# A change to a kernel

A Trainium2 kernel in raw Bass. Each change is traced through the code before it is run; then its result is given, and at the end why.

## The inputs

From the reference program:

~~~python
D_MODEL = 1024
BATCH = 1
SEQ = 256
DEPTH = 2
HEAD_DIM = 64
MLA_HEADS = 6
MLA_NOPE = 64
MLA_ROPE = 32
MLA_V = 64
MLA_QK = MLA_NOPE + MLA_ROPE
Q_LORA = 256
KV_LORA = 128
SWA_HEADS = 6
SWA_KV_HEADS = 2
SWA_GROUP = SWA_HEADS // SWA_KV_HEADS
WINDOW = 128
SB_HEADS = 4
BLOCK = 128
NUM_BUCKETS = 32
MAX_DISTANCE = 128
D_FF = 2816
ROPE_THETA = 10000.0
EPS = 1e-6
MLA_WIDTH = MLA_HEADS * MLA_V
SWA_WIDTH = SWA_HEADS * HEAD_DIM
SB_WIDTH = SB_HEADS * HEAD_DIM
D_MIX = MLA_WIDTH + SWA_WIDTH + SB_WIDTH
IN_SIZES = (Q_LORA, KV_LORA, MLA_ROPE,
            SWA_HEADS * HEAD_DIM, SWA_KV_HEADS * HEAD_DIM, SWA_KV_HEADS * HEAD_DIM,
            3 * SB_HEADS * HEAD_DIM)
D_IN = Q_LORA + KV_LORA + MLA_ROPE + (SWA_HEADS + 2 * SWA_KV_HEADS) * HEAD_DIM + 3 * SB_HEADS * HEAD_DIM
RET_HEADS = D_MODEL // 128
RET_QK_DIM = 64
RET_V_DIM = 128
RET_QK = RET_HEADS * RET_QK_DIM
RET_V = RET_HEADS * RET_V_DIM
CHUNK = 128
ROPE_BASE = 10000.0
POOL_WINDOWS = (2, 4, 8, 16)
def setup_inputs(seed=0):
    out = dict(first_inputs(seed))
    for name, value in second_inputs(seed + 1).items():
        if name != "x":
            out[name + "_2"] = value
    return out
def setup_inputs(seed=0):
    import zlib
    import numpy as np
    out = dict(_drawn_inputs(seed))
    spreads = {}
    factors = {'q_a_norm': 4.73,
     'mla_q_norm': 5.117,
     'mla_k_norm': 5.285,
     'swa_q_norm': 4.613,
     'swa_k_norm': 5.065,
     'sinks': 8.0,
     'b_ada_2': 4.198,
     'norm1_2': 8.0,
     'pool_scale_2': 3.045,
     'norm2_2': 7.736,
     'final_norm_2': 2.843}
    for name, (base, spread) in spreads.items():
        noise = np.random.default_rng([zlib.crc32(name.encode()), seed]).standard_normal(out[name].shape)
        drawn = base * np.exp(spread * noise) if base else spread * noise
        out[name] = __import__('jax').numpy.asarray(drawn.astype(out[name].dtype))
    for name, factor in factors.items():
        out[name] = (out[name] * factor).astype(out[name].dtype)
    return out
~~~

## The kernel

This version passes the check below. Parts that the changes do not touch are left out, as marked.

~~~python
from contextlib import ExitStack
import math
import numpy as np
import concourse.bass as bass
from concourse import mybir
F32 = mybir.dt.float32
F32R = mybir.dt.float32r
I32 = mybir.dt.int32
BF16 = mybir.dt.bfloat16
ALU = mybir.AluOpType
ACT = mybir.ActivationFunctionType
AX = mybir.AxisListType.X
P = 128
SEQ = 256
NT = SEQ // P
D = 1024
KD = D // P
DFF = 2816
DEPTH = 2
EPS = 1e-6
MH, MQK, MNOPE, MROPE, MV = 6, 96, 64, 32, 64
QL, KVL = 256, 128
WH, WKV, HD = 6, 2, 64
# ... lines 24 to 30 left out
NBUCKET, MAXDIST = 32, 128
MASKED = -1e30
RH, RQK, RV = 8, 64, 128
POOLW = (2, 4, 8, 16)
D_IN2 = 2 * RH * RQK + 2 * RH * RV + 512 + 2 * D
SLOT = 1024
RING = 6
STRIPS = DFF // 256
UNITS_FFN = 4 * STRIPS + 2 * STRIPS
UNITS_MID1 = 16 + 2 + 2 + 8
UNITS_MID2 = 44 + 8 + 2 + 4 + 8
MOD_RING = 4
MOD_FIRST = [0, 9, 18, 24]
N_MOD = 30
# ... lines 45 to 52 left out
C_ID, C_TRI, C_ONES = 0, 128, 256
# ... lines 54 to 61 left out
A_T = 0
A_S = 3072
A_X = 4608
# ... lines 65 to 78 left out
def bucket_thresholds():
    n = np.arange(0, MAXDIST + 1)
    half = NBUCKET // 2
# ... lines 82 to 85 left out
def constants():
# ... lines 87 to 102 left out
    half = MROPE // 2
# ... lines 104 to 107 left out
    half = RQK // 2
# ... lines 109 to 126 left out
V_N1, V_N2, V_ON = V_NORMG + 48, V_NORMG + 64, V_NORMG + 80
# ... lines 128 to 133 stand in the diff
def build(nc, A, out):
    with ExitStack() as ctx:
        def sb(name, shape, dt=F32):
            return ctx.enter_context(nc.sbuf_tensor(name, shape, dt))
        sems = {}
        def S(name):
            if name not in sems:
                sems[name] = ctx.enter_context(nc.semaphore(name))
            return sems[name]
# ... lines 143 to 145 left out
        hhi = sb("hT_hi", [P, KD, SEQ], F32R)
        hlo = sb("hT_lo", [P, KD, SEQ], F32R)
        ahi = sb("actT_hi", [P, 2, SEQ], F32R)
        alo = sb("actT_lo", [P, 2, SEQ], F32R)
# ... lines 150 to 153 left out
        modc = sb("mod_cols", [P, 8 * N_MOD])
# ... lines 155 to 158 left out
        sink = sb("sinks_row", [P, WH])
        rope1 = sb("rope_first", [P, 2, NT, 16])
        stat = sb("stat", [P, 96])
# ... lines 162 to 167 stand in the diff
        arena = sb("arena", [P, A_END])
        bank = [ctx.enter_context(nc.psum_tensor(f"bank{i}", [P, 512], F32)) for i in range(8)]
# ... lines 170 to 174 left out
        ones_col = con[:, C_ONES:C_ONES + 1]
# ... lines 176 to 180 left out
        gate_b = ar(A_S, 1024)
        modw = ar(A_MOD, MOD_RING * D).rearrange("p (r n) -> p r n", r=MOD_RING)
        xn = ar(A_X, 2048).rearrange("p (t n) -> p t n", t=NT)
# ... lines 184 to 208 left out
        qkT2 = ar(A_T, 2048).rearrange("p (h n) -> p h n", h=8)
# ... lines 210 to 217 stand in the diff
                if blk == 0:
                    phases.append(("ffn", n, dict(f=2 * l, gu=A["w_ffn1_gu"][l], down=A["w_ffn1_down"][l], g=V_NORMG + 24 * l, mod=m0, half=0.5)))
                    n += UNITS_FFN
# ... lines 221 to 224 left out
                else:
# ... lines 226 to 228 left out
                    n += UNITS_FFN
        def copy_qk(copy, g):
            if g < 6:
# ... lines 232 to 237 stand in the diff
            sp.dma_start(con[:, :], A["con"]).then_inc(S("const_loaded"), 16)
            sp.dma_start(x[:, :, :], A["x"][0].rearrange("(t p) n -> p t n", p=P)).then_inc(S("x_loaded"), 16)
            def gu_pair(slot, wait, w, k0, col):
                sp.wait_ge(S("lo_done"), wait)
                for half in range(2):
                    src = w.rearrange("(k p) (s n) -> p k s n", p=P, s=2)[:, k0:k0 + 4, half, bass.ds(col, 256)]
                    dst = raw[:, slot:slot + 2, :].rearrange("p u (k s n) -> p (u k) s n", k=2, s=2)[:, :, half, :]
                    sp.dma_start(dst, src).then_inc(S(f"w_loaded{slot // 2}"), 16)
            def rows_pair(slot, wait, w, k0):
                sp.wait_ge(S("lo_done"), wait)
                for u in range(2):
                    src = w[bass.ds(k0 + u * P, P), :]
                    sp.dma_start(raw[:, slot + u, :], src).then_inc(S(f"w_loaded{slot // 2}"), 16)
# ... lines 251 to 253 left out
            def strip_pairs(n0, w, k_chunks, col, width):
                wv = w.rearrange("(k p) n -> p k n", p=P)
                for u in range(k_chunks // 2):
                    nn = n0 + u
                    if u % 2 == 0:
                        sp.wait_ge(S("lo_done"), nn - RING + 2)
                    dst = raw[:, nn % RING, 0:2 * width].rearrange("p (k n) -> p k n", k=2)
                    sp.dma_start(dst, wv[:, 2 * u:2 * u + 2, col:col + width]).then_inc(S(f"w_loaded{nn % RING // 2}"), 16)
            for kind, n0, a in phases:
# ... lines 263 to 271 left out
                elif kind == "mid1":
# ... lines 273 to 277 left out
                    sp.wait_ge(S("lo_done"), nn - RING + 2)
                    wv = A["w_uq"][l].rearrange("(k p) n -> p k n", p=P)
                    for u in range(2):
                        dst = raw[:, (nn + u) % RING, 0:576].rearrange("p (k n) -> p k n", k=2)
                        sp.dma_start(dst, wv[:, :, 288 * u:288 * (u + 1)]).then_inc(S(f"w_loaded{nn % RING // 2}"), 16)
                    nn = n0 + 18
                    sp.wait_ge(S("lo_done"), nn - RING + 2)
# ... lines 285 to 290 left out
                else:
# ... lines 292 to 298 left out
                    sp.wait_ge(S("lo_done"), nn - RING + 2)
# ... lines 300 to 305 left out
                        rows_pair(nn % RING, nn - RING + 2, A["w_pool_o_2"][l], P * k)
# ... lines 307 to 313 stand in the diff
            sp.wait_ge(S("out_stored"), 16)
        @block.gpsimd
        def _(pool):
            rows = ar(A_X, 3 * P).rearrange("p (t n) -> p t n", t=3)
            def vec_rows(tile, at, src, r):
                pool.dma_start(rows[at:at + r, tile, :], src).then_inc(S("rows_loaded"), 16)
# ... lines 320 to 332 left out
            def mod_load(w, k, col, slot, wait):
                need(pool, S("mod_used"), wait)
                pool.dma_start(modw[:, slot, :], w[k * P:(k + 1) * P, bass.ds(col, D)]).then_inc(S(f"mod_loaded{slot}"), 16)
            m = 0
            f = 0
# ... lines 338 to 344 stand in the diff
                            for q in range(KD):
                                mod_load(A[w[0]][w[1]], q, D * c, q % MOD_RING, 8 * c + q - MOD_RING + 1)
# ... lines 347 to 356 left out
        def _(act):
            seq = [0]
            def then(ins):
                seq[0] += 1
                ins.then_inc(S("act_step"), 1)
                act.wait_ge(S("act_step"), seq[0])
            def hi(slot, width, loaded, free):
                act.wait_ge(S(f"w_loaded{slot // 2}"), loaded)
                act.wait_ge(S("mm_done"), free)
                nc.scalar.activation(whi[:, slot, 0:width], raw[:, slot, 0:width], ACT.Copy).then_inc(S("hi_done"), 1)
            def hi_static(n, width):
                hi(n % RING, width, 32 * (n // RING), n - RING + 1)
# ... lines 369 to 385 left out
            r1 = rope1[:, :, :, :].rearrange("p a t n -> p (a t n)")
# ... lines 387 to 400 stand in the diff
                    act.wait_ge(S("hf_ready"), tr[0] + 1)
                    nc.scalar.activation(hhi[:, dst0 + c:dst0 + c + w // SEQ, :].rearrange("p k n -> p (k n)"),
                                         hf[:, tr[0] % 2, 0:w], ACT.Copy).then_inc(S("hhi_done"), 1)
                    tr[0] += 1
            ffn_n, x_n, o_n, mid1_n, mid2_n = [0], [0], [0], [0], [0]
            def gate_rows(half):
                x_n[0] += 1
                act.wait_ge(S("gate_rows"), x_n[0])
                for h in range(2):
                    ins = nc.scalar.activation(gate_b[:, 512 * h:512 * (h + 1)], bank[6 + h][:, :], ACT.Copy, scale=half)
                ins.then_inc(S("gate_ready"), 1)
            def rms_sqrt(name, ap):
                cnt[name] = cnt.get(name, 0) + 1
# ... lines 414 to 419 stand in the diff
                split_groups(0, KD)
                if kind == "ffn":
                    f = ffn_n[0]
                    ffn_n[0] += 1
                    def silu(j, end):
                        act.wait_ge(S("mm_done"), end)
# ... lines 426 to 428 left out
                    def act_hi(j, used):
                        act.wait_ge(S("actT_ready"), STRIPS * f + j + 1)
                        act.wait_ge(S("mm_done"), used)
                        nc.scalar.activation(ahi[:, :, :].rearrange("p k n -> p (k n)"), bank[ATB][:, :], ACT.Copy)\
                            .then_inc(S("ahi_done"), 1)
                    def units(c, i, lo_, hi_):
# ... lines 435 to 441 stand in the diff
                            c = n0 + 4 + 6 * s
                            units(c, i, 0, 4)
                            act_hi(2 * i + s, 12 * i + c)
                            units(c, i, 4, 6)
# ... lines 446 to 453 stand in the diff
                    mid1_n[0] += 1
                    if l > 0:
                        act.wait_ge(S("heads_normed"), l)
                        act.wait_ge(S("mix_ready"), l)
                        for dst, src in ((gq96[:, 0, :], "mla_q_norm"), (gq96[:, 1, :], "mla_k_norm"),
                                         (gw64[:, 0, :], "swa_q_norm"), (gw64[:, 1, :], "swa_k_norm"), (sink[:, :], "sinks")):
# ... lines 460 to 466 stand in the diff
                            nc.scalar.activation(proj[:, 0, 512 * (s - 1):512 * s], bank[2 * (s - 1)][:, :], ACT.Copy).then_inc(S("strip_copied0"), 1)
                    act.wait_ge(S("mm_done"), n0 + 16)
                    nc.scalar.activation(proj[:, 0, 1536:D_IN], bank[6][:, 0:D_IN - 1536], ACT.Copy).then_inc(S("strip_copied0"), 1)
# ... lines 470 to 479 left out
                    act.wait_ge(S("mm_done"), n0 + 20)
# ... lines 481 to 496 left out
                    for h in range(12):
# ... lines 498 to 504 left out
                        if h >= 1:
# ... lines 506 to 508 left out
                            nc.scalar.activation(pt_t[:, (h - 1) % 2, :], bank[2 + (h - 1) % 2][:, 0:384], ACT.Copy).then_inc(S("pt_copied"), 1)
# ... lines 510 to 512 left out
                    nc.scalar.activation(pt_t[:, 1, :], bank[3][:, 0:384], ACT.Copy).then_inc(S("pt_copied"), 1)
                    act.wait_ge(S("sink_diff"), m + 1)
                    nc.scalar.activation(esink, esink, ACT.Exp).then_inc(S("sink_exp"), 1)
                    for h in range(SH):
# ... lines 517 to 519 left out
                        then(nc.scalar.activation(pt_t[:, r, :], pt_t[:, r, :], ACT.Exp, scale=-1.0))
# ... lines 521 to 534 stand in the diff
                    def strip(s):
                        act.wait_ge(S("mm_done"), n0 + 4 * s + 4)
# ... lines 537 to 547 left out
                        else:
                            dst = {0: qk2[:, 0, 0:512], 1: qk2[:, 0, 512:1024], 2: v2[:, 0, 0:512], 3: v2[:, 0, 512:1024], 6: p2[:, 0, :]}[s]
                            nc.scalar.activation(dst, b[:, :], ACT.Copy).then_inc(S("strip2_copied0"), 1)
                    def split_strip(s):
                        for u in range(4):
                            hi_static(n0 + 4 * s + u, SLOT)
# ... lines 554 to 561 stand in the diff
                                act.wait_ge(S("qkT2_ready"), 4 * m + g + 1)
                                nc.scalar.activation(qkT2[:, 2 * g:2 * g + 2, :].rearrange("p h n -> p (h n)"), bank[6 + g % 2][:, :], ACT.Copy)\
# ... lines 564 to 580 left out
                    act.wait_ge(S("mm_done"), n0 + 52)
# ... lines 582 to 585 left out
                    hi_static(n0 + 52, 256)
                    hi_static(n0 + 53, 256)
# ... lines 588 to 597 stand in the diff
            V = nc.vector
            seq = [0]
            def then(ins):
                seq[0] += 1
                ins.then_inc(S("dve_step"), 1)
                dve.wait_ge(S("dve_step"), seq[0])
            def lo(slot, width, ready):
                dve.wait_ge(S("hi_done"), ready)
                V.tensor_tensor(wlo[:, slot, 0:width], raw[:, slot, 0:width], whi[:, slot, 0:width].bitcast(F32),
                                ALU.subtract).then_inc(S("lo_done"), 1)
            def lo_static(n, width):
                lo(n % RING, width, n + 1)
            V.memset(stat[:, 0:4], 0.0).then_inc(S("lo_done"), RING)
            V.memset(stat[:, 4:8], 0.0).then_inc(S("mm_done"), RING)
            V.memset(stat[:, 8:12], 0.0).then_inc(S("hi_done"), RING)
            V.memset(zero_hi[:, :].bitcast(F32), 0.0).then_inc(S("zero_ready"), 1)
            V.memset(relb1, 0.0).then_inc(S("zero_ready"), 1)
            def mod_unit(k, m, chunk, cond, first_free):
# ... lines 616 to 621 left out
                else:
                    dve.wait_ge(S("mod_used"), m)
                    V.scalar_tensor_tensor(modacc[:, :], w, sc, modacc[:, :], ALU.mult, ALU.add).then_inc(S("mod_used"), 1)
# ... lines 625 to 627 left out
            def mod_store(chunk):
                dve.wait_ge(S("mod_summed"), chunk + 1)
                at = bass.ds(8 * chunk, 8)
                V.tensor_tensor(modc[:, at], bank[MB][:, 0:8], vec[:, at], ALU.add).then_inc(S("mod_stored"), 1)
# ... lines 632 to 669 left out
            for q in range(6):
                need(dve, S("bias_summed"), q)
                q0, kb, c0 = (0, P, P)[q // 2], (0, 0, 1)[q // 2], 16 * (q % 2)
                V.tensor_tensor(reached, posf_q[:, q0:q0 + P].unsqueeze(1).broadcast_to([P, 16, P]),
                                posf_k[:, kb, c0:c0 + 16].unsqueeze(2).broadcast_to([P, 16, P]), ALU.is_ge).then_inc(S("reached"), 1)
# ... lines 675 to 687 left out
            tr, turned = [0], [0]
            cnt = {}
            def rope(tiles, cos, sin, heads, half, sem):
                tmp = ar(A_T, 4 * heads * half).rearrange("p (q h n) -> p q h n", q=4, h=heads)
# ... lines 692 to 710 left out
            def norm_stage(k):
                dve.wait_ge(S("ss_ready"), k)
                V.tensor_scalar(stat[:, 2:4], stat[:, 0:2], 1.0 / D, EPS, ALU.mult, ALU.add).then_inc(S("ms_ready"), 1)
# ... lines 714 to 721 stand in the diff
                        dve.wait_ge(S("tr_ready"), turned[0] + c // 2 + 1)
                    else:
# ... lines 724 to 730 stand in the diff
                        else:
                            ins = V.tensor_scalar(dst, src, scale[:, k:k + 1], shift[:, k:k + 1], ALU.mult, ALU.add)
                    ins.then_inc(S("hf_ready"), 1)
                def low(c):
                    g = tr[0] + c // 2
                    w = min(2, chunks - c) * SEQ
                    dve.wait_ge(S("hhi_done"), g + 1)
                    dve.wait_ge(S("hf_ready"), g + 1)
                    V.tensor_tensor(hlo[:, dst0 + c:dst0 + c + w // SEQ, :].rearrange("p k n -> p (k n)"), hf[:, g % 2, 0:w],
                                    hhi[:, dst0 + c:dst0 + c + w // SEQ, :].rearrange("p k n -> p (k n)").bitcast(F32),
                                    ALU.subtract).then_inc(S("hlo_done"), 1)
                for c in range(0, chunks, 2):
                    scaled(c)
                    if c >= 2:
                        low(c - 2)
                low(2 * ((chunks - 1) // 2))
                tr[0] += (chunks + 1) // 2
# ... lines 748 to 775 stand in the diff
                    before, in_loop = MOD_PLAN[f]
                    def cond_of(c):
                        return 0 if c < 18 else 1
                    def gated(j):
                        for t in range(NT):
                            dve.wait_ge(S("silu_done"), 2 * (STRIPS * f + j) + t + 1)
# ... lines 782 to 785 left out
                    def act_lo(j):
                        dve.wait_ge(S("ahi_done"), STRIPS * f + j + 1)
                        V.tensor_tensor(alo[:, :, :].rearrange("p k n -> p (k n)"), bank[ATB][:, :],
                                        ahi[:, :, :].rearrange("p k n -> p (k n)").bitcast(F32), ALU.subtract).then_inc(S("alo_done"), 1)
                    def units(c, i, lo_, hi_):
# ... lines 791 to 797 stand in the diff
                    if before is not None:
                        mod_store(before)
                    with dve.Fori(0, STRIPS // 2) as i:
# ... lines 801 to 814 left out
                elif kind == "mid1":
                    m = mid1_n[0]
                    l = a["l"]
# ... lines 818 to 824 stand in the diff
                            V.tensor_copy(proj[:, 1, 512 * (s - 1):512 * s], bank[2 * (s - 1) + 1][:, :]).then_inc(S("strip_copied1"), 1)
                    dve.wait_ge(S("mm_done"), n0 + 16)
# ... lines 827 to 836 left out
                    V.tensor_scalar(stat[:, 12:28], stat[:, 12:28], 1.0 / HD, EPS, ALU.mult, ALU.add).then_inc(S("lat_ms"), 1)
# ... lines 838 to 859 left out
                    dve.wait_ge(S("mm_done"), n0 + 20)
# ... lines 861 to 873 left out
                    V.tensor_scalar(stat[:, 32:56], stat[:, 32:56], 1.0 / MQK, EPS, ALU.mult, ALU.add).then_inc(S("head_ms"), 1)
# ... lines 875 to 893 left out
                    for h in range(12):
# ... lines 895 to 900 left out
                        scale = MQK ** -0.5 if h < MH else HD ** -0.5
# ... lines 902 to 917 left out
                    for h in range(SH):
# ... lines 919 to 934 left out
                        V.tensor_tensor(z, z, con[:, C_MASKA:C_MASKA + 384], ALU.add).then_inc(S("zs_ready"), 1)
                    dve.wait_ge(S("pv_done"), 16 * m + 16)
                    rs = rsum[:, 0:24].rearrange("p (h t) -> p t h", t=NT)
                    for t in range(NT):
                        b0, b1 = bank[4 + t], bank[6 + t]
                        V.tensor_tensor(mix[:, t, 0:512].rearrange("p (h n) -> p h n", n=64), b0[:, :].rearrange("p (h n) -> p h n", n=64),
                                        rs[:, t, 0:8].unsqueeze(2).broadcast_to([P, 8, 64]), ALU.mult)
                        V.tensor_tensor(mix[:, t, 512:768].rearrange("p (h n) -> p h n", n=64), b1[:, 0:256].rearrange("p (h n) -> p h n", n=64),
                                        rs[:, t, 8:12].unsqueeze(2).broadcast_to([P, 4, 64]), ALU.mult)
# ... lines 944 to 949 stand in the diff
                    V.tensor_reduce(ms[:, 1, :], sqm[:, :, 384:768], AX, ALU.add)
                    then(V.tensor_reduce(ms[:, 2, :], sqm[:, :, 768:1024], AX, ALU.add))
                    V.tensor_scalar(stat[:, 8:12], stat[:, 8:12], 1.0 / 384, EPS, ALU.mult, ALU.add)
                    V.tensor_scalar(stat[:, 12:14], stat[:, 12:14], 1.0 / 256, EPS, ALU.mult, ALU.add).then_inc(S("mix_ms"), 1)
                    rooted("mix_ms", stat[:, 8:14])
                    for t in range(NT):
                        for g, (c0, c1) in enumerate(((0, 384), (384, 768), (768, 1024))):
# ... lines 957 to 963 stand in the diff
                    m = mid2_n[0]
                    l = a["l"]
                    mid2_n[0] += 1
                    def split_strip(s):
                        for u in range(4):
                            lo_static(n0 + 4 * s + u, SLOT)
                    def strip(s):
                        if s in (0, 1, 2, 3, 6):
                            dve.wait_ge(S("mm_done"), n0 + 4 * s + 4)
# ... lines 973 to 980 stand in the diff
                            dve.wait_ge(S("strip2_copied1"), 5 * m + 2)
# ... lines 982 to 1005 left out
                    V.tensor_scalar(stat[:, 8:24], stat[:, 8:24], 1.0 / RV, EPS, ALU.mult, ALU.add).then_inc(S("ret_ms"), 1)
# ... lines 1007 to 1030 left out
                    dve.wait_ge(S("mm_done"), n0 + 52)
                    for t in range(NT):
                        for h in range(2):
                            c = slice(512 * h, 512 * (h + 1))
                            ins = V.tensor_tensor(gates[:, t, c], gates[:, t, c], bank[2 * t + h][:, :], ALU.mult)
                    ins.then_inc(S("ret_gated"), 1)
# ... lines 1037 to 1042 stand in the diff
                            c = slice(1024 + 512 * h, 1024 + 512 * (h + 1))
                            ins = V.tensor_tensor(gates[:, t, c], gates[:, t, c], bank[2 * t + h][:, :], ALU.mult)
# ... lines 1045 to 1051 stand in the diff
            norm_stage(k)
            dve.wait_ge(S("xn0_ready"), k)
            dve.wait_ge(S("xn1_ready"), k)
            dve.wait_ge(S("final_gain"), 16)
            V.tensor_tensor(xn, xn, gate_b.unsqueeze(1).broadcast_to([P, NT, D]), ALU.mult).then_inc(S("out_ready"), 1)
        @block.tensor
        def _(pe):
            T = nc.tensor
            def products(o, c, t, wh, wl, start, stop, hi_=hhi, lo_=hlo):
                sh, sl = hi_[:, c, P * t:P * (t + 1)], lo_[:, c, P * t:P * (t + 1)]
                T.matmul(o, sh, wh, start=start, stop=False)
                T.matmul(o, sh, wl, start=False, stop=False)
                return T.matmul(o, sl, wh, start=False, stop=stop)
            def strip_unit(slot, ready, u, last, banks, width, hi_=hhi, lo_=hlo):
                pe.wait_ge(S("lo_done"), ready)
                for k in range(2):
                    wh = whi[:, slot, k * width:(k + 1) * width]
                    wl = wlo[:, slot, k * width:(k + 1) * width]
# ... lines 1070 to 1082 stand in the diff
            rows = ar(A_X, 3 * P).rearrange("p (t n) -> p t n", t=3)
            for t in range(3):
                r = P if t < 2 else V_ROWS2
                T.transpose(bank[t][:, 0:r], rows[0:r, t, :], ident[0:r, 0:r]).then_inc(S("vecT_ready"), 1)
# ... lines 1087 to 1092 left out
            for q in range(6):
# ... lines 1094 to 1101 left out
                if q == 2:
# ... lines 1103 to 1118 stand in the diff
                for k in range(KD):
                    col = modc[:, 8 * chunk + k:8 * chunk + k + 1].broadcast_to([P, P])
                    ins = T.matmul(bank[6 + k // 4][:, P * (k % 4):P * (k % 4 + 1)], col, ident, start=True, stop=True)
                ins.then_inc(S("gate_rows"), 1)
            ph, ffn_n, mid1_n, mid2_n = [0], [0], [0], [0]
# ... lines 1124 to 1153 stand in the diff
                        for s in range(2):
                            c = n0 + 4 + 6 * s
                            pe.wait_ge(S("act_ready"), STRIPS * f + 2 * i + s + 1)
                            gate_up(c, i, 0, 2)
                            turn(2 * i + s)
                            gate_up(c, i, 2, 4)
                            down(c + 4, i, 2 * i + s, False)
                        if in_loop is not None:
# ... lines 1162 to 1169 stand in the diff
                    widths = [512, 512, 512, D_IN - 1536]
# ... lines 1171 to 1176 stand in the diff
                    pe.wait_ge(S("hlo_done"), tr[0])
# ... lines 1178 to 1180 left out
                    for u in range(2):
# ... lines 1182 to 1185 left out
                        ins.then_inc(S("mm_done"), 1)
# ... lines 1187 to 1212 left out
                    def pv(h, probs):
# ... lines 1214 to 1218 left out
                        T.matmul(bank[b + 1][:, c], probs[:, 2 * P:3 * P], v[1], start=False, stop=True).then_inc(S("pv_done"), 1)
                    for i in range(14):
                        if i < 12:
# ... lines 1222 to 1225 left out
                            T.matmul(bank[i % 2][:, P:384], q[:, P:SEQ], k, start=True, stop=True).then_inc(S("scores_ready"), 1)
# ... lines 1227 to 1238 left out
                    for i in range(SH + 2):
                        if i < SH:
# ... lines 1241 to 1246 left out
                            T.matmul(bank[i % 2][:, SEQ:384], k[:, P:SEQ], q[:, P:SEQ], start=True, stop=True).then_inc(S("scores_ready"), 1)
                        if 1 <= i <= SH:
# ... lines 1249 to 1256 left out
                            T.matmul(b[:, 2 * P:3 * P], tri, u[:, 2 * P:3 * P], start=True, stop=True).then_inc(S("stick_sum"), 1)
                        if i >= 2:
                            h = i - 2
                            pe.wait_ge(S("sb_probs"), SH * m + h + 1)
# ... lines 1261 to 1271 stand in the diff
                    by_dve = [0, 1, 2, 3, 6]
# ... lines 1273 to 1276 left out
                    def strip(s):
                        if s >= 3:
# ... lines 1279 to 1284 stand in the diff
                    pe.wait_ge(S("rope2_done"), m + 1)
# ... lines 1286 to 1298 left out
                    for i in range(RH + 1):
                        if i < RH:
# ... lines 1301 to 1305 left out
                            T.matmul(bank[6 + i % 2][:, SEQ:384], k[:, P:SEQ], q[:, P:SEQ], start=True, stop=True).then_inc(S("ret_scores"), 1)
                        if i >= 1:
# ... lines 1308 to 1314 left out
                            T.matmul(bank[2 + h // 4][:, c], pr[:, 2 * P:3 * P], v1, start=False, stop=True).then_inc(S("ret_pv"), 1)
# ... lines 1316 to 1318 left out
                    pe.wait_ge(S("ret_ready"), m + 1)
# ... lines 1320 to 1328 stand in the diff
                        w = con2[:, C2_POOL + 384 * g:C2_POOL + 384 * (g + 1)]
                        s0, s1 = (p2[:, t, P * g:P * (g + 1)] for t in range(NT))
                        T.matmul(b[:, c0:c0 + P], s0, w[:, 0:P], start=True, stop=True)
# ... lines 1332 to 1336 left out
                    for u in range(2):
                        n = n0 + 52 + u
# ... lines 1339 to 1345 stand in the diff
                            ins = T.matmul(o, wl, hhi[:, g, :], start=False, stop=True)
                        ins.then_inc(S("mm_done"), 1)
                        tr[0] += 1
                    pe.wait_ge(S("ret_gated"), m + 1)
                    pe.wait_ge(S("hlo_done"), tr[0])
                    for u in range(4):
                        n = n0 + 54 + u
# ... lines 1353 to 1363 stand in the diff
          "w_pool_grp_2", "pool_scale_2", "w_pool_o_2", "w_out_2", "norm2_2", "w_ffn_in_2", "w_ffn_out_2", "final_norm_2"]
# ... lines 1365 to 1378 left out
~~~

## The check

Each version is built for the chip and then run in the instruction-level simulator with its race detector on. The run must end, and the outputs must be finite and agree with the reference within bounds. A version can fail by a data race, a semaphore race, a deadlock, NaN or inf, wrong values, a read of memory that it has not written, or a refusal by the build. The simulator fills memory that was never written with NaN and refuses most reads of bytes that still belong to an earlier tile. The race detector takes semaphore waits and drains, with what follows from them, as order. Queue order serves between TensorE's matmuls and transposes, except in the row-tile case below; on another engine it does not order a compute instruction's write after an earlier compute instruction's read, whatever the distance. It also counts as data races, when nothing orders them, two engines on one PSUM bank and 32-partition quadrant, reads included; two matmuls from different row tiles of one tiling mode into one bank and quadrant; and two Pool instructions in which different Q7 cores both read or both write the same 16 partitions, the cores being counted from each operand's start partition. A wait on an engine's compute instruction covers its earlier compute instructions. Most reads of SBUF or PSUM bytes last written under another tensor's name are refused, padding included.

## Change 1, to the kernel above

~~~diff
--- before.py
+++ after.py
@@ -128,6 +128,8 @@
 V_QA, V_KVA, V_PS = V_NORMG + 96, V_NORMG + 100, V_NORMG + 102
 V_ROWS2 = V_PS + 8 - 256
 TRB = (6, 7, 4, 5)
+TRB_FFN = (6, 7, 2, 3)
+PREFETCH = 4
 def need(eng, sem, value):
     if not isinstance(value, int) or value > 0:
         eng.wait_ge(sem, value)
@@ -162,6 +164,7 @@
         sclA = sb("scale_cols", [P, 8])
         nmax = sb("neg_max", [P, 24])
         rsum = sb("row_sums", [P, 24])
+        table_col = sb("table_col", [P, 1])
         esink = sb("sink_exp_t", [P, 12])[:, :]
         latg = sb("latent_gains", [P, 3])
         zero_hi = sb("zero", [P, P], F32R)
@@ -210,8 +213,6 @@
         con2 = ar(A_C2, C2_END)
         n = RING
         phases = []
-        ffn = dict(first=[], second=[])
-        t_index = 0
         for blk in range(2):
             for l in range(DEPTH):
                 m0 = MOD_FIRST[2 * blk + l]
@@ -232,6 +233,7 @@
                 return copy(mlaT[0:MQK, 2 * g:2 * g + 2, :].rearrange("p h n -> p (h n)"), bank[g % 4][0:MQK, :])
             k = min(2, 9 - 2 * (g - 6))
             return copy(pairT[:, 2 * (g - 6):2 * (g - 6) + k, :].rearrange("p h n -> p (h n)"), bank[g % 4][:, 0:256 * k])
+        total_units = n
         block = ctx.enter_context(nc.Block())
         @block.sync
         def _(sp):
@@ -307,7 +309,7 @@
                     for k in range(0, KD, 2):
                         nn = n0 + 58 + k
                         rows_pair(nn % RING, nn - RING + 2, A["w_out_2"][l], P * k)
-            sp.wait_ge(S("x_done"), len(phases) + 1)
+            sp.wait_ge(S("x_done"), NT * (len(phases) + 1))
             sp.dma_start(gate_b, A["final_norm_2"].partition_broadcast(P)).then_inc(S("final_gain"), 16)
             sp.wait_ge(S("out_ready"), 1)
             sp.dma_start(out[0].rearrange("(t p) n -> p t n", p=P), xn).then_inc(S("out_stored"), 16)
@@ -338,7 +340,7 @@
             for k, (kind, _, _) in enumerate([("start", 0, 0)] + phases):
                 if kind == "mid1" or kind == "mid2":
                     continue
-                need(pool, S("x_done"), k if k > 1 else 0)
+                need(pool, S("x_done"), NT * k if k > 1 else 0)
                 for w, c0, c1 in (MOD_START if kind == "start" else MOD_BESIDE[f]):
                     if m == 0:
                         for c in range(c0, c1):
@@ -387,14 +389,16 @@
             nc.scalar.activation(r1, r1, ACT.Sin).then_inc(S("rope_ready"), 1)
             tr = [0]
             def norm_stage(k):
-                act.wait_ge(S("x_done"), k)
                 for t in range(NT):
+                    act.wait_ge(S("x_done"), NT * (k - 1) + t + 1)
                     ins = nc.scalar.activation(xn[:, t, :], x[:, t, :], ACT.Square, accum_out=stat[:, t:t + 1])
                 ins.then_inc(S("ss_ready"), 1)
                 act.wait_ge(S("ms_ready"), k)
                 nc.scalar.activation(stat[:, 2:4], stat[:, 2:4], ACT.Sqrt).then_inc(S("rms_ready"), 1)
                 act.wait_ge(S("rstd_ready"), k)
-                nc.scalar.activation(xn[:, 0, :], x[:, 0, :], ACT.Copy, scale=stat[:, 4:5]).then_inc(S("xn0_ready"), 1)
+                for h in range(2):
+                    c = slice(512 * h, 512 * (h + 1))
+                    nc.scalar.activation(xn[:, 0, c], x[:, 0, c], ACT.Copy, scale=stat[:, 4:5]).then_inc(S("xn0_ready"), 1)
             def split_groups(dst0, chunks):
                 for c in range(0, chunks, 2):
                     w = min(2, chunks - c) * SEQ
@@ -414,6 +418,11 @@
                 act.wait_ge(S(name), cnt[name])
                 nc.scalar.activation(ap, ap, ACT.Sqrt).then_inc(S(name + "_root"), 1)
             cnt = {}
+            def prefetch(n):
+                for u in range(PREFETCH if n < total_units else 0):
+                    hi_static(n + u, SLOT)
+                nc.scalar.activation(table_col[:, :], ones_col, ACT.Sqrt)
+            prefetch(RING)
             for kind, n0, a in phases:
                 o_n[0] += 1
                 norm_stage(o_n[0])
@@ -435,7 +444,6 @@
                         for u in range(lo_, hi_):
                             m = c + u
                             hi(m % RING, SLOT, 64 * i + 32 * (m // RING), 12 * i + m - RING + 1)
-                    units(n0, 0, 0, 4)
                     silu(0, n0 + 4)
                     with act.Fori(0, STRIPS // 2) as i:
                         for s in range(2):
@@ -446,8 +454,9 @@
                             silu(2 * i + s + 1, 12 * i + c + 4)
                     c = n0 + 4 + 12 * (STRIPS // 2)
                     act_hi(STRIPS - 1, c)
+                    gate_rows(a["half"])
                     units(c, 0, 0, 2)
-                    gate_rows(a["half"])
+                    prefetch(n0 + UNITS_FFN)
                 elif kind == "mid1":
                     l = a["l"]
                     m = mid1_n[0]
@@ -460,7 +469,7 @@
                             act.dma_start(dst, A[src][l].partition_broadcast(P)).then_inc(S("gains_loaded"), 16)
                     widths = [512, 512, 512, D_IN - 1536]
                     for s in range(4):
-                        for u in range(4):
+                        for u in range(4 if s else 0):
                             hi_static(n0 + 4 * s + u, 2 * widths[s])
                         if s >= 1:
                             act.wait_ge(S("mm_done"), n0 + 4 * s)
@@ -521,14 +530,17 @@
                         nc.scalar.activation(pt_t[:, r, :], pt_t[:, r, :], ACT.Ln, bias=1.0).then_inc(S("ln_ready"), 1)
                         act.wait_ge(S("zs_ready"), k + 1)
                         nc.scalar.activation(pt_t[:, r, :], sc_t[:, r, :], ACT.Exp).then_inc(S("sb_probs"), 1)
+                    for u in range(4):
+                        hi_static(n0 + 20 + u, SLOT)
                     act.wait_ge(S("heads_out"), m + 1)
                     sqm = ar(A_PROJ, 2048).rearrange("p (t n) -> p t n", t=NT)
                     nc.scalar.activation(sqm, mix, ACT.Square).then_inc(S("sqm_ready"), 1)
                     rms_sqrt("mix_ms", stat[:, 8:14])
                     split_groups(0, KD)
-                    for u in range(8):
+                    gate_rows(1.0)
+                    for u in range(4, 8):
                         hi_static(n0 + 20 + u, SLOT)
-                    gate_rows(1.0)
+                    prefetch(n0 + UNITS_MID1)
                 else:
                     m = mid2_n[0]
                     mid2_n[0] += 1
@@ -554,8 +566,8 @@
                     if m == 0:
                         act.dma_start(con2, A["con2"]).then_inc(S("const2_loaded"), 16)
                     for s in range(7):
-                        split_strip(s)
                         if s >= 1:
+                            split_strip(s)
                             strip(s - 1)
                         if s == 4:
                             for g in (1, 3):
@@ -588,10 +600,13 @@
                     split_groups(4, 4)
                     for u in range(4):
                         hi_static(n0 + 54 + u, SLOT)
+                    for u in range(4):
+                        hi_static(n0 + 58 + u, SLOT)
                     split_groups(0, KD)
-                    for u in range(8):
+                    gate_rows(1.0)
+                    for u in range(4, 8):
                         hi_static(n0 + 58 + u, SLOT)
-                    gate_rows(1.0)
+                    prefetch(n0 + UNITS_MID2)
             norm_stage(o_n[0] + 1)
         @block.vector
         def _(dve):
@@ -714,8 +729,10 @@
                 dve.wait_ge(S("rms_ready"), k)
                 V.reciprocal(stat[:, 4:6], stat[:, 2:4]).then_inc(S("rstd_ready"), 1)
                 dve.wait_ge(S("rstd_ready"), k)
-                V.tensor_scalar(xn[:, 1, :], x[:, 1, :], stat[:, 5:6], None, ALU.mult).then_inc(S("xn1_ready"), 1)
-            def split_groups(dst0, chunks, scale, shift, products=None):
+                for h in range(2):
+                    c = slice(512 * h, 512 * (h + 1))
+                    V.tensor_scalar(xn[:, 1, c], x[:, 1, c], stat[:, 5:6], None, ALU.mult).then_inc(S("xn1_ready"), 1)
+            def split_groups(dst0, chunks, scale, shift, products=None, banks=TRB):
                 def scaled(c):
                     g = tr[0] + c // 2
                     if products is None:
@@ -724,7 +741,7 @@
                         dve.wait_ge(S("mm_done"), products + c // 2)
                     need(dve, S("hlo_done"), g - 1)
                     for k in range(c, min(c + 2, chunks)):
-                        src = bank[TRB[g % 4]][:, 256 * (k - c):256 * (k - c + 1)]
+                        src = bank[banks[c // 2]][:, 256 * (k - c):256 * (k - c + 1)]
                         dst = hf[:, g % 2, 256 * (k - c):256 * (k - c + 1)]
                         if shift is None:
                             ins = V.tensor_scalar(dst, src, scale[:, k:k + 1], None, ALU.mult) if scale is not None else V.tensor_copy(dst, src)
@@ -748,28 +765,35 @@
                 if products is None:
                     turned[0] += (chunks + 1) // 2
             def finish_x(k, end):
+                for u in range(PREFETCH if end < total_units else 0):
+                    lo_static(end + u, SLOT)
                 dve.wait_ge(S("gate_ready"), k)
-                dve.wait_ge(S("mm_done"), end)
                 tmp = ar(A_X, 2048).rearrange("p (t n) -> p t n", t=NT)
                 for t in range(NT):
+                    if t == 0:
+                        dve.wait_ge(S("block0_done"), k)
+                    else:
+                        dve.wait_ge(S("mm_done"), end)
                     for h in range(2):
                         c = slice(512 * h, 512 * (h + 1))
                         ins = V.tensor_tensor(tmp[:, t, c], bank[2 * t + h][:, :], gate_b[:, c], ALU.mult)
-                then(ins)
-                V.tensor_tensor(x[:, :, :], x[:, :, :], tmp, ALU.add).then_inc(S("x_done"), 1)
+                    then(ins)
+                    V.tensor_tensor(x[:, t, :], x[:, t, :], tmp[:, t, :], ALU.add).then_inc(S("x_done"), 1)
             def scale_cols(a):
                 dve.wait_ge(S("mod_stored"), a["mod"] + 2)
                 sc = modc[:, 8 * (a["mod"] + 1):8 * (a["mod"] + 2)]
                 then(V.scalar_tensor_tensor(sclA[:, :], sc, 1.0, vec[:, a["g"]:a["g"] + 8], ALU.add, ALU.mult))
             dve.wait_ge(S("x_loaded"), 16)
-            V.memset(stat[:, 16:20], 0.0).then_inc(S("x_done"), 1)
+            V.memset(stat[:, 16:20], 0.0).then_inc(S("x_done"), NT)
+            for u in range(PREFETCH):
+                lo_static(RING + u, SLOT)
             phase = [0]
             ffn_n, mid1_n, mid2_n = [0], [0], [0]
             for kind, n0, a in phases:
                 phase[0] += 1
                 scale_cols(a)
                 norm_stage(phase[0])
-                split_groups(0, KD, sclA, modc[:, 8 * a["mod"]:8 * (a["mod"] + 1)])
+                split_groups(0, KD, sclA, modc[:, 8 * a["mod"]:8 * (a["mod"] + 1)], banks=TRB_FFN if kind == "ffn" else TRB)
                 if kind == "ffn":
                     f = ffn_n[0]
                     ffn_n[0] += 1
@@ -791,7 +815,6 @@
                         for u in range(lo_, hi_):
                             m = c + u
                             lo(m % RING, SLOT, 12 * i + m + 1)
-                    units(n0, 0, 0, 4)
                     if before is not None:
                         mod_units(0, 8, before, cond_of(before))
                     gated(0)
@@ -818,7 +841,7 @@
                     mid1_n[0] += 1
                     widths = [512, 512, 512, D_IN - 1536]
                     for s in range(4):
-                        for u in range(4):
+                        for u in range(4 if s else 0):
                             lo_static(n0 + 4 * s + u, 2 * widths[s])
                         if s >= 1:
                             dve.wait_ge(S("mm_done"), n0 + 4 * s)
@@ -944,6 +967,8 @@
                         ins = V.tensor_copy(mix[:, t, 768:1024], b1[:, 256:512])
                     ins.then_inc(S("heads_out"), 1)
                     sqm = ar(A_PROJ, 2048).rearrange("p (t n) -> p t n", t=NT)
+                    for u in range(4):
+                        lo_static(n0 + 20 + u, SLOT)
                     dve.wait_ge(S("sqm_ready"), m + 1)
                     ms = stat[:, 8:14].rearrange("p (g t) -> p g t", t=NT)
                     V.tensor_reduce(ms[:, 0, :], sqm[:, :, 0:384], AX, ALU.add)
@@ -957,7 +982,7 @@
                             ins = V.tensor_scalar(mix[:, t, c0:c1], mix[:, t, c0:c1], stat[:, 8 + 2 * g + t:9 + 2 * g + t], None, ALU.mult)
                     ins.then_inc(S("mix_ready"), 1)
                     split_groups(0, KD, vec[:, V_ON + 8 * l:V_ON + 8 * l + 8], None)
-                    for u in range(8):
+                    for u in range(4, 8):
                         lo_static(n0 + 20 + u, SLOT)
                     finish_x(phase[0], n0 + {"ffn": UNITS_FFN, "mid1": UNITS_MID1, "mid2": UNITS_MID2}[kind])
                 else:
@@ -973,8 +998,8 @@
                             dst = {0: qk2[:, 1, 0:512], 1: qk2[:, 1, 512:1024], 2: v2[:, 1, 0:512], 3: v2[:, 1, 512:1024], 6: p2[:, 1, :]}[s]
                             V.tensor_copy(dst, bank[2 * (s % 3) + 1][:, :]).then_inc(S("strip2_copied1"), 1)
                     for s in range(7):
-                        split_strip(s)
                         if s >= 1:
+                            split_strip(s)
                             strip(s - 1)
                         if s == 2:
                             dve.wait_ge(S("strip2_copied0"), 11 * m + 2)
@@ -1037,6 +1062,8 @@
                     split_groups(4, 4, vec[:, V_PS + 4 * l:V_PS + 4 * l + 4], None, products=n0 + 53)
                     for u in range(4):
                         lo_static(n0 + 54 + u, SLOT)
+                    for u in range(4):
+                        lo_static(n0 + 58 + u, SLOT)
                     dve.wait_ge(S("mm_done"), n0 + 58)
                     for t in range(NT):
                         for h in range(2):
@@ -1045,7 +1072,7 @@
                     then(ins)
                     V.tensor_tensor(gates[:, :, 0:D], gates[:, :, 0:D], gates[:, :, D:2 * D], ALU.add).then_inc(S("merged_ready"), 1)
                     split_groups(0, KD, None, None)
-                    for u in range(8):
+                    for u in range(4, 8):
                         lo_static(n0 + 58 + u, SLOT)
                     finish_x(phase[0], n0 + {"ffn": UNITS_FFN, "mid1": UNITS_MID1, "mid2": UNITS_MID2}[kind])
             k = phase[0] + 1
@@ -1070,13 +1097,15 @@
                     for t in range(NT):
                         ins = products(bank[banks[t]][:, 0:width], 2 * u + k, t, wh, wl, u == 0 and k == 0, last and k == 1)
                 ins.then_inc(S("mm_done"), 1)
-            def rows_unit(slot, ready, c, first, last, hi_, lo_):
+            def rows_unit(slot, ready, c, first, last, hi_, lo_, ends=False):
                 pe.wait_ge(S("lo_done"), ready)
                 for t in range(NT):
                     for h in range(2):
                         wh = whi[:, slot, 512 * h:512 * (h + 1)]
                         wl = wlo[:, slot, 512 * h:512 * (h + 1)]
                         ins = products(bank[2 * t + h][:, :], c, t, wh, wl, first, last, hi_, lo_)
+                    if ends and t == 0:
+                        ins.then_inc(S("block0_done"), 1)
                 ins.then_inc(S("mm_done"), 1)
             pe.wait_ge(S("const_loaded"), 16)
             pe.wait_ge(S("rows_loaded"), 13 * 16)
@@ -1103,16 +1132,19 @@
                     mod_sum(0)
             mod_sum(1)
             tr = [0]
-            def transposes(src, chunks):
+            def transposes(src, chunks, banks=TRB, halves=False):
                 for c in range(0, chunks, 2):
-                    g = tr[0]
-                    need(pe, S("hf_ready"), g - 3)
+                    if halves and c % 4 == 0:
+                        for t in range(NT):
+                            pe.wait_ge(S(f"xn{t}_ready"), 2 * (ph[0] - 1) + c // 4 + 1)
                     for k in range(c, min(c + 2, chunks)):
                         for t in range(NT):
-                            ins = T.transpose(bank[TRB[g % 4]][:, 256 * (k - c) + P * t:256 * (k - c) + P * (t + 1)],
+                            ins = T.transpose(bank[banks[c // 2]][:, 256 * (k - c) + P * t:256 * (k - c) + P * (t + 1)],
                                               src[:, t, P * k:P * (k + 1)], ident)
                     ins.then_inc(S("tr_ready"), 1)
                     tr[0] += 1
+            def hT_ready(c):
+                pe.wait_ge(S("hlo_done"), tr[0] - KD // 2 + c // 2 + 1)
             def gate_rows(chunk):
                 pe.wait_ge(S("mod_stored"), chunk + 1)
                 pe.wait_ge(S("hf_ready"), tr[0])
@@ -1124,30 +1156,29 @@
             pe.wait_ge(S("zero_ready"), 1)
             for kind, n0, a in phases:
                 ph[0] += 1
-                pe.wait_ge(S("xn0_ready"), ph[0])
-                pe.wait_ge(S("xn1_ready"), ph[0])
-                transposes(xn, KD)
-                pe.wait_ge(S("hlo_done"), tr[0])
+                transposes(xn, KD, TRB_FFN if kind == "ffn" else TRB, halves=True)
                 if kind == "ffn":
                     f = ffn_n[0]
                     ffn_n[0] += 1
                     before, in_loop = MOD_PLAN[f]
                     def gate_up(c, i, lo_, hi_):
                         for u in range(lo_, hi_):
+                            if isinstance(i, int):
+                                hT_ready(2 * u)
                             strip_unit((c + u) % RING, 12 * i + c + u + 1, u, u == 3, GB, 512)
                     def down(c, i, j, last):
                         pe.wait_ge(S("alo_done"), STRIPS * f + j + 1)
                         for u in range(2):
-                            rows_unit((c + u) % RING, 12 * i + c + u + 1, u, False, last and u == 1, ahi, alo)
+                            rows_unit((c + u) % RING, 12 * i + c + u + 1, u, False, last and u == 1, ahi, alo, last and u == 1)
                     def turn(j):
                         pe.wait_ge(S("act_ready"), STRIPS * f + j + 1)
                         for k in range(2):
                             for t in range(NT):
                                 ins = T.transpose(bank[ATB][:, 256 * k + P * t:256 * k + P * (t + 1)], act_t[:, t, P * k:P * (k + 1)], ident)
                         ins.then_inc(S("actT_ready"), 1)
+                    gate_up(n0, 0, 0, 4)
                     for b in range(4):
                         T.matmul(bank[b][:, :], zero_hi[:, :], hhi[:, 0:2, :].rearrange("p k n -> p (k n)"), start=True, stop=False)
-                    gate_up(n0, 0, 0, 4)
                     if before is not None:
                         mod_sum(before)
                     with pe.Fori(0, STRIPS // 2) as i:
@@ -1162,8 +1193,9 @@
                             mod_sum(i + in_loop)
                     c = n0 + 4 + 12 * (STRIPS // 2)
                     turn(STRIPS - 1)
+                    pe.wait_ge(S("alo_done"), STRIPS * (f + 1))
+                    gate_rows(a["mod"] + 2)
                     down(c, 0, STRIPS - 1, True)
-                    gate_rows(a["mod"] + 2)
                 elif kind == "mid1":
                     m = mid1_n[0]
                     mid1_n[0] += 1
@@ -1171,6 +1203,8 @@
                     for s in range(4):
                         for u in range(4):
                             n = n0 + 4 * s + u
+                            if s == 0:
+                                hT_ready(2 * u)
                             strip_unit(n % RING, n + 1, u, u == 3, (2 * s, 2 * s + 1), widths[s])
                     pe.wait_ge(S("lat_ready"), m + 1)
                     transposes(lat, 3)
@@ -1261,11 +1295,11 @@
                             pv(12 + h, pt_t[:, h % 2, :])
                     pe.wait_ge(S("mix_ready"), m + 1)
                     transposes(mix, KD)
-                    pe.wait_ge(S("hlo_done"), tr[0])
+                    gate_rows(a["mod"] + 2)
                     for u in range(8):
                         n = n0 + 20 + u
-                        rows_unit(n % RING, n + 1, u, u == 0, u == 7, hhi, hlo)
-                    gate_rows(a["mod"] + 2)
+                        hT_ready(u)
+                        rows_unit(n % RING, n + 1, u, u == 0, u == 7, hhi, hlo, u == 7)
                 else:
                     m = mid2_n[0]
                     mid2_n[0] += 1
@@ -1279,6 +1313,8 @@
                             copied(s - 3)
                         for u in range(4):
                             n = n0 + 4 * s + u
+                            if s == 0:
+                                hT_ready(2 * u)
                             strip_unit(n % RING, n + 1, u, u == 3, (2 * (s % 3), 2 * (s % 3) + 1), 512)
                     for s in range(4):
                         strip(s)
@@ -1320,9 +1356,9 @@
                     for s in range(8, 11):
                         copied(s)
                     transposes(ret, KD)
-                    pe.wait_ge(S("hlo_done"), tr[0])
                     for u in range(8):
                         n = n0 + 44 + u
+                        hT_ready(u)
                         rows_unit(n % RING, n + 1, u, u == 0, u == 7, hhi, hlo)
                     for g in range(4):
                         b, c0 = bank[6 + g // 2], 256 * (g % 2)
@@ -1339,7 +1375,7 @@
                         pe.wait_ge(S("lo_done"), n + 1)
                         for k in range(2):
                             g = 2 * u + k
-                            o = bank[TRB[tr[0] % 4]][:, 256 * k:256 * (k + 1)]
+                            o = bank[TRB[u]][:, 256 * k:256 * (k + 1)]
                             wh, wl = (w[:, n % RING, P * k:P * (k + 1)] for w in (whi, wlo))
                             T.matmul(o, wh, hhi[:, g, :], start=True, stop=False)
                             T.matmul(o, wh, hlo[:, g, :], start=False, stop=False)
@@ -1353,11 +1389,11 @@
                         rows_unit(n % RING, n + 1, 4 + u, u == 0, u == 3, hhi, hlo)
                     pe.wait_ge(S("merged_ready"), m + 1)
                     transposes(gates, KD)
-                    pe.wait_ge(S("hlo_done"), tr[0])
+                    gate_rows(a["mod"] + 2)
                     for u in range(8):
                         n = n0 + 58 + u
-                        rows_unit(n % RING, n + 1, u, u == 0, u == 7, hhi, hlo)
-                    gate_rows(a["mod"] + 2)
+                        hT_ready(u)
+                        rows_unit(n % RING, n + 1, u, u == 0, u == 7, hhi, hlo, u == 7)
 INPUTS = ["x", "c", "positions", "rel_bias", "norm_g", "w_mod", "b_mod", "w_ffn1_gu", "w_ffn1_down", "w_in", "q_a_norm",
           "kv_a_norm", "w_uq", "w_ukv", "mla_q_norm", "mla_k_norm", "swa_q_norm", "swa_k_norm", "sinks", "out_norm",
           "w_out", "w_ffn2_gu", "w_ffn2_down", "c_2", "w_ada_2", "b_ada_2", "norm1_2", "w_in_2", "w_ret_o_2",
~~~

### Trace

1. Diff in order.
- Constants: `TRB_FFN = (6, 7, 2, 3)`, `PREFETCH = 4`. A `[P, 1]` tensor `table_col`. Dead names removed, and `total_units` added.
- SP and Pool: `x_done` targets scaled by NT.
- ACT `norm_stage`: per-block `x_done` waits, and `xn0_ready` incremented twice per call.
- ACT: `prefetch`, with first units moved out of ffn, mid1 and mid2; `gate_rows` moved ahead of the last units; units 20..23 and 58..61 split earlier.
- DVE: `xn1_ready` incremented twice per call; `split_groups` banks by `c // 2`; `finish_x` by block with `block0_done`; matching `lo` moves.
- PE: `rows_unit(ends)`, `transposes(banks, halves)`, `hT_ready`, zero matmuls after the first `gate_up`, `gate_rows` moved.

2. Phase count. `MOD_FIRST = [0, 9, 18, 24]` with `N_MOD = 30`, three chunks a phase (shift, scale, gate at `mod`, `mod+1`, `mod+2`), gives 3+3+2+2 = 10 phases. The final norm is call 11.

3. `x_done`. The seed adds 2, and each `finish_x` adds one per block. ACT waits `NT * (k - 1) + t + 1`: call 1 waits 1 and 2; call 2 waits 3 and 4; call 11 waits 21 and 22. SP waits 2*11 = 22 before `gate_b` is overwritten, which is all of them. Pool uses `NT * k`. These counts agree.

4. Does block 0 of ACT's Square collide with DVE's tmp, both in A_X? DVE reads `tmp[:, 0, :]` in the add whose increment ACT waits for, and afterwards touches only tmp block 1. The block 1 Square waits for the second increment. The places are disjoint until released.

5. `block0_done`. In ffn only the last `down`, at u == 1, has `ends` true; in mid1 and mid2, u == 7. One per phase, so `wait_ge(S("block0_done"), k)` with k = 1, 5, 10 is exact. Block 0 fills banks 0 and 1, block 1 fills banks 2 and 3, and the PE matmuls complete in program order, as the Trainium skill's page on TensorE says. DVE reads banks 0 and 1 while PE writes 2 and 3: different banks, no collision.

6. Prefetch and deadlock. At start n = 6: units 6..9 need `mm_done` 1..4, and the seed is 6. At the end of a phase, units end..end+3 need `mm_done` end-5..end-2, reached before the last unit. DVE `lo` for end+3 needs `hi` of end+3, which ACT issues after `gate_rows`; ACT's gate rows need only PE's `gate_rows`, which now stands before the last units. SP loads pair end+2 at `lo_done` end-2, available earlier. In mid2, units 58..61 need `mm_done` n0+53..n0+56; PE reaches n0+56 with units 54 and 55, already split by both engines. In mid1, units 20..23 need at most n0+18. No cycle appears.

7. FFN banks. Transposes go to 6, 7, 2, 3. Banks 2 and 3 were read by DVE in the previous `finish_x`; PE waits for `xn1_ready` of the present call, later on DVE. The zero matmuls now follow `gate_up(n0, 0, 0, 4)`, whose `hT_ready(6)` waits for the fourth `hlo_done` of the phase, after DVE's bank 3 read. `gate_rows` into 6 and 7 in ffn follows `alo_done` of STRIPS*(f+1), which comes after the ATB readers and the earlier DVE work.

8. Mid banks. `mix`, `ret` and `gates` each use 6, 7, 4, 5 with `hT_ready(u)`: for u = 0 `tr-3`, for u = 7 `tr`. `gate_rows` waits `hf_ready` at `tr[0]` before touching 6 and 7. The dropped `hf_ready` wait is replaced in `gates` by `merged_ready`, on DVE after the earlier reads. Some users in mid1 and mid2 are left out, and nothing is inferred from them.

9. `table_col` is written from `ones_col`, a column of con loaded at the start, in legal fp32 SBUF. Nobody reads it.

10. `xn0_ready` and `xn1_ready` in PE: `2 * (ph[0] - 1) + c // 4 + 1`. Phase 1: c = 0 waits 1 and c = 4 waits 2. Phase 5: 9, 10. Phase 10: 19, 20. Chunks 0..3 lie in columns 0..511, the first half. Correct.

11. Are there other waits on these two names? The printed end of the DVE program, which no hunk alters, reads `norm_stage(k)`, then `dve.wait_ge(S("xn0_ready"), k)`, `dve.wait_ge(S("xn1_ready"), k)`, then `V.tensor_tensor(xn, xn, gate_b..., ALU.mult)`. Here k = 11. Before the change the 11th increment was the final call's. Now each call adds 2: after call 5 the value is 10, call 6 makes it 12, and after call 10 it is 20. So 11 is passed in phase 6; the final call's writes need 22.

12. Does anything else order DVE's final multiply after ACT's two `xn[:, 0, c]` copies of call 11? ACT issues them after `rstd_ready` = 11. DVE raises that same increment, writes its `xn[:, 1, c]` halves, then waits on the two stale values and on `final_gain`. `final_gain` depends on SP's `x_done` >= 22, raised by DVE before the norm. The last ACT event DVE has waited for is `rms_ready` 11, which precedes the copies. The multiply reads and writes `xn` block 0 with no order against ACT. Its own block 1 halves also lack a completion wait; the Trainium skill's Vector page says DRAIN does not make a same-engine read-after-write safe.

13. Weighing. Counts, banks and slots of the phases hold as far as printed. The stale final waits leave the ACT copy and the DVE multiply of `xn` unordered on every schedule. The loose wait is not itself an ambiguity among concurrent increments; its consequence is conflicting SBUF accesses. The forecast is that the run reaches the final stage and the detector reports a data race on `xn`.

Verdict before the run: it fails with a data race (chance of passing: 4 in 100).

### Result

The version failed with a data race.

~~~text
RaceCondition: Single-core race (core 0)
READ(arena) without proper synchronization with prior op WRITE(arena) which is DVE instruction #1878, but this READ is only synchronized with DVE instructions through #1877.
Prior Instruction I-6434 : DVE TensorScalarPtr wait:S[rstd_ready]>=11 out=[dt.float32@arena_set+5632:[[15360, 128], [1, 512]]] in=[dt.float32@x_set+1024:[[2048, 128], [1, 512]], dt.float32@stat_set+5:[[96, 128], [1, 1]]] op0=AluOpType.mult reverse0=False op1=AluOpType.bypass reverse1=False apply_transpose=False is_tensor_scalar_addr=False is_scalar_tensor_tensor=False is_tensor_tensor_scan=False negate_second_output=False  update:S[xn1_ready]++1
Current Instruction I-6439 : DVE TensorTensor wait:S[final_gain]>=16 out=[dt.float32@arena_set+4608:[[15360, 128], [1, 2048]]] in=[dt.float32@arena_set+4608:[[15360, 128], [1, 2048]], dt.float32@arena_set+3072:[[15360, 128], [0, 2], [1, 1024]]] op=AluOpType.mult  update:S[out_ready]++1
~~~

## Trying a fix

Steps 11 and 12 found this. The printed wait on rstd_ready>=11 marks call 11; I-6434, DVE instruction #1878, is its last xn block 1 write, and I-6439 reads it ordered only through #1877. Both final waits must ask for `2 * k`, 22, since each call adds two.

~~~diff
--- before.py
+++ after.py
@@ -1078,6 +1078,6 @@
             k = phase[0] + 1
             norm_stage(k)
-            dve.wait_ge(S("xn0_ready"), k)
-            dve.wait_ge(S("xn1_ready"), k)
+            dve.wait_ge(S("xn0_ready"), 2 * k)
+            dve.wait_ge(S("xn1_ready"), 2 * k)
             dve.wait_ge(S("final_gain"), 16)
             V.tensor_tensor(xn, xn, gate_b.unsqueeze(1).broadcast_to([P, NT, D]), ALU.mult).then_inc(S("out_ready"), 1)
~~~

Eleven calls of `norm_stage` raise each semaphore to exactly 22, so both waits can be met and cover the ACT copies of block 0 and the DVE halves of block 1 before the multiply. No new cycle arises, because neither producer waits for the multiply. The message names an instruction near the end of the program, so the earlier phases have probably been examined. A wrong value hidden until the output comparison remains the main risk. Chance of passing: 92 in 100.

The patched version passed the check.

The run confirms that no race or wrong value remains in the simulator; the patched version was not run on a chip. The patch cures the fault: both waits now cover all of call 11 and give up nothing that the change set out to do. One reading in the cause is false: I-6434 is not the "last xn block 1 write". Its output at 5632 with 512 columns is the first half, and the second starts at 6144.

## Why change 1 failed

The rule that decides the case is that a wait orders the increments it counts, not a later increment, and the code's arithmetic shows what was counted. Before the change, one increment per call made the unchanged target `k` exact at the final norm.

A chip is exposed too (not run): DRAIN does not cover the same-engine read, as step 12 says, and the Trainium skill's overview says engines synchronise only through semaphores. Block 0 can be multiplied before ACT writes it.

The trace in hindsight. The forecast was right, and by the real cause. Steps 10 and 11 decided it, and both hold. Step 12 led with ACT's copies against the multiply; the message names the other pair that the step also gave, DVE's own block 1 half. The `x_done` targets of step 3 and the unit targets of step 6 hold when recounted.

Step 8 left some bank users open because their lines are left out, and step 9 did not show ACT's wait for `con`. The patched version passes with those parts unchanged, which settles them for the checker only. The trace named no second fault outside the final waits, and the run shows none.

To carry over. When a change splits one semaphore increment per call into several, recompute every wait on that name, including those after the loop that the diff leaves alone. A cumulative target that is too low passes calls earlier and does not by itself order the call it was meant for; that call is then safe only if something else orders it.
